# A change to a kernel

A Trainium2 kernel in raw Bass. Each change is traced through the code before it is run; then its result is given, and at the end why.

## The inputs

From the reference program:

~~~python
D_MODEL = 1024
BATCH = 1
SEQ = 256
DEPTH = 1
ATT_HEADS = 8
HEAD_DIM = 64
ATT_WIDTH = ATT_HEADS * HEAD_DIM
MOBA_BLOCK = 256
MOBA_TOPK = 3
MOBA_QCHUNK = 32
REL_BUCKETS = 32
REL_MAX_DIST = 128
SSM_WIDTH = D_MODEL // 2
SSM_GROUP = 16
SSM_GROUPS = SSM_WIDTH // SSM_GROUP
SSM_STATE = 64
DT_MIN = 1e-3
DT_MAX = 1e-1
N_BRANCH = 2
IN_WIDTH = 3 * ATT_WIDTH + SSM_WIDTH + N_BRANCH * D_MODEL
N_EXPERTS = 32
TOP_K = 4
D_FF = D_MODEL
SWIGLU_ALPHA = 1.702
SWIGLU_LIMIT = 7.0
MOE_BLOCK = 256
RMS_EPS = 1e-6
N_MOD = 6
kernel_name = "hybrid_s5_moba_moe_adaln_block"
_drawn_inputs = setup_inputs
def setup_inputs(seed: int = 0) -> dict:
    key = jax.random.key(seed)
    ks = iter(jax.random.split(key, 32))
    f32 = jnp.float32
    L, D, G, P, C = DEPTH, D_MODEL, SSM_GROUPS, SSM_STATE, SSM_GROUP
    def nrm(shape, scale):
        return jax.random.normal(next(ks), shape, f32) * scale
    return {
        "x": nrm((BATCH, SEQ, D), 1.0),
        "c": nrm((BATCH, D), 1.0),
        "rel_bias": nrm((REL_BUCKETS, ATT_HEADS), 0.5),
        "w_ada": nrm((L, D, N_MOD * D), 0.5 * D ** -0.5),
        "b_ada": nrm((L, N_MOD * D), 0.02),
        "g_pre_mix": 1.0 + nrm((L, D), 0.05),
        "g_post_mix": 1.0 + nrm((L, D), 0.05),
        "g_pre_ffn": 1.0 + nrm((L, D), 0.05),
        "g_post_ffn": 1.0 + nrm((L, D), 0.05),
        "w_in": nrm((L, D, IN_WIDTH), D ** -0.5),
        "ssm_a_re": -0.5 + nrm((L, G, P), 0.01),
        "ssm_a_im": math.pi * jnp.arange(P, dtype=f32)[None, None, :] + nrm((L, G, P), 0.01),
        "ssm_log_dt": jax.random.uniform(next(ks), (L, G), f32,
                                         minval=math.log(DT_MIN), maxval=math.log(DT_MAX)),
        "ssm_b_re": nrm((L, G, P, C), (2 * C) ** -0.5),
        "ssm_b_im": nrm((L, G, P, C), (2 * C) ** -0.5),
        "ssm_c_re": nrm((L, G, C, P), (2 * P) ** -0.5 * 4.0),
        "ssm_c_im": nrm((L, G, C, P), (2 * P) ** -0.5 * 4.0),
        "ssm_d": nrm((L, SSM_WIDTH), 1.0),
        "w_glu": nrm((L, SSM_WIDTH, 2 * SSM_WIDTH), SSM_WIDTH ** -0.5),
        "w_ssm_out": nrm((L, SSM_WIDTH, D), SSM_WIDTH ** -0.5),
        "w_att_out": nrm((L, ATT_WIDTH, D), ATT_WIDTH ** -0.5),
        "w_out": nrm((L, D, D), D ** -0.5),
        "w_router": nrm((L, D, N_EXPERTS), D ** -0.5),
        "b_router": nrm((L, N_EXPERTS), 0.01),
        "w_exp_in": nrm((L, N_EXPERTS, D, 2 * D_FF), D ** -0.5),
        "b_exp_in": nrm((L, N_EXPERTS, 2 * D_FF), 0.01),
        "w_exp_out": nrm((L, N_EXPERTS, D_FF, D), D_FF ** -0.5),
        "b_exp_out": nrm((L, N_EXPERTS, D), 0.01),
    }
def setup_inputs(seed=0):
    import zlib
    import numpy as np
    out = dict(_drawn_inputs(seed))
    spreads = {}
    factors = {'g_post_ffn': 4.236,
     'ssm_a_re': 6.972,
     'b_router': 4.014,
     'b_exp_in': 8.0,
     'b_exp_out': 8.0}
    for name, (base, spread) in spreads.items():
        noise = np.random.default_rng([zlib.crc32(name.encode()), seed]).standard_normal(out[name].shape)
        drawn = base * np.exp(spread * noise) if base else spread * noise
        out[name] = __import__('jax').numpy.asarray(drawn.astype(out[name].dtype))
    for name, factor in factors.items():
        out[name] = (out[name] * factor).astype(out[name].dtype)
    return out
~~~

## The kernel

This version passes the check below. Parts that the changes do not touch are left out, as marked.

~~~python
from contextlib import ExitStack
import math
import numpy as np
import concourse.bass as bass
from concourse import mybir
F32 = mybir.dt.float32
F32R = mybir.dt.float32r
I32 = mybir.dt.int32
U32 = mybir.dt.uint32
ALU = mybir.AluOpType
ACT = mybir.ActivationFunctionType
AX = mybir.AxisListType.X
P = 128
D = 1024
T = 256
TT = T // P
KD = D // P
HEADS, HD = 8, 64
AW = HEADS * HD
SW = D // 2
KS = SW // P
GROUPS, GC, GP = 32, 16, 64
ST = GROUPS * GP // P
BUCKETS, MAX_DIST = 32, 128
NE, TOPK, FF = 32, 4, 1024
CAP = {"B": P, "H": P // 2, "Q": P // 4}
UNIT = P // 2
LIMIT, ALPHA = 7.0, 1.702
EPS = 1e-6
MASKED = -1.0e30
NOWHERE = 1000.0
GELU_C = math.sqrt(2.0 / math.pi)
ROUND = 12582912.0
C_ID, C_ONE, C_TRI, C_IOTA = 0, P, 2 * P, 3 * P
C_EVEN = 4 * P
C_ODD = C_EVEN + 1
C_KEY = C_ODD + 1
C_KEYC = C_KEY + NE
C_E = C_KEYC + 1
C_RANK = C_E + 1
C_HALF = C_RANK + NE
C_DIAG = C_HALF + P
C_HOT = C_DIAG + NE
N_HOT = 2 * T - 1
C_QUART = C_HOT + N_HOT
C_N = C_QUART + 2 * P
MIX = ["sc1a", "sc1b", "sh1a", "sh1b", "u", "gt1a", "q", "gt1b", "k", "sh2a", "v", "sh2b", "ga0", "ga1",
       "sc2a", "gs0", "sc2b", "gs1", "gt2a", "glu", "gt2b", "ao", "so", "wo0", "wo1"]
ADA = ["sc1a", "sc1b", "sh1a", "sh1b", "gt1a", "gt1b", "sh2a", "sh2b", "sc2a", "sc2b", "gt2a", "gt2b"]
ADA_BANK = [4, 5, 4, 5, 3, 3, 3, 3, 0, 1, 0, 1]
SPLIT_ADA = 4
ADA_HEAD = {1: 8, 2: 9, 4: 10, 5: 11}
ADA_ROW = {n: 2 * ["sh1", "sc1", "gt1", "sh2", "sc2", "gt2"].index(n[:3]) + (n[3] == "b") for n in ADA}
MIX_SLOTS = 4
PW = 4096
GATHERS = ["B", "QQHH", "HHH", "QBQ", "HHH", "QBQ", "HHH", "QBQ", "HHH", "QBQ", "HQQ"]
KIND = "".join(GATHERS)
FIRST_OF = [sum(map(len, GATHERS[:g])) for g in range(len(GATHERS) + 1)]
GROUP_OF = [g for g, kinds in enumerate(GATHERS) for _ in kinds]
assert len(KIND) == NE and KIND[0] == "B"
WIDTH = [sum(CAP[k] for k in kinds) for kinds in GATHERS]
COLUMN = [sum(CAP[KIND[q]] for q in range(FIRST_OF[GROUP_OF[p]], FIRST_OF[GROUP_OF[p] + 1])
              if "BHQ".index(KIND[q]) < "BHQ".index(KIND[p]) or (KIND[q] == KIND[p] and q < p)) for p in range(NE)]
XE_W = max(WIDTH)
BY_SIZE = [p for kind in "BHQ" for p in range(NE) if KIND[p] == kind]
N_BIG, N_HALF = KIND.count("B"), KIND.count("H")
SLOTS = 15
SLOT_W = 2048
SLOT_AT = [8, 9, 10, 11, 2, 3, 4, 5, 6, 7, 0, 1, 12, 13, 14]
def parts(g):
    n = 512 // WIDTH[g]
    return [(g, k, n) for k in range(0, KD, n)]
ROUNDS = parts(0)
FIRST_ROUNDS = len(ROUNDS)
ROUNDS_AT = {p: [] for p in range(NE)}
for g in range(len(GATHERS) - 1):
    n = -(-len(parts(g + 1)) // len(GATHERS[g]))
    for t in range(len(GATHERS[g])):
        ROUNDS_AT[FIRST_OF[g] + t] = parts(g + 1)[n * t:n * t + n]
        ROUNDS += ROUNDS_AT[FIRST_OF[g] + t]
THROUGH = [sum(r[0] <= g for r in ROUNDS) for g in range(len(GATHERS))]
CHUNK = [sum(2 if q == "B" else 1 for q in KIND[:p]) for p in range(NE + 1)]
LOADS = [(0, "in", k) for k in range(8)] + [(0, "out", k) for k in range(4)] + [(1, "in", k) for k in range(8)]
for p in range(2, NE):
    LOADS += [(p, "in", k) for k in range(8)] + [(p - 1, "out", k) for k in range(4)]
LOADS += [(NE - 1, "out", k) for k in range(4)]
LOAD = {what: n for n, what in enumerate(LOADS)}
PASSES = -(-(T - CAP["Q"]) // UNIT)
FILLS = []
for name in MIX:
    if name in ("glu", "ao"):
        FILLS += [(name, b, "act") for b in range(4)]
    elif name == "so":
        FILLS += [(name, b, "dve") for b in range(4)]
    elif name not in ADA and name[:2] != "wo":
        FILLS += [(name, b, "act") for b in range(2)]
FILLS += [(f"wo{n}", a, "act") for a in range(TT) for n in range(2)]
FILL = {(name, b): f for f, (name, b, _) in enumerate(FILLS)}
def used_up(n):
    return 1 + max(f for f, (name, _, _) in enumerate(FILLS) if name == MIX[n])
def emptied(f):
    who = FILLS[f][2]
    return who, sum(x[2] == who for x in FILLS[:f + 1])
def constants():
    c = np.zeros((P, C_N), np.float32)
# ... lines 106 to 133 left out
class Steps:
    def __init__(self, eng, sem):
        self.eng, self.sem, self.n, self.at = eng, sem, 0, 0
    def do(self, ins):
        ins.then_inc(self.sem, 1)
        self.n += 1
    def settle(self):
        self.eng.wait_ge(self.sem, self.at + self.n)
def build(nc, x, c, rel_bias, w_ada, b_ada, g_pre_mix, g_post_mix, g_pre_ffn, g_post_ffn, w_in,
          ssm_a_re, ssm_a_im, ssm_log_dt, ssm_b_re, ssm_b_im, ssm_c_re, ssm_c_im, ssm_d, w_glu,
          w_ssm_out, w_att_out, w_out, w_router, b_router, w_exp_in, b_exp_in, w_exp_out, b_exp_out,
          const, bias_line, bias_rows, out):
    ctx = ExitStack()
    with ctx:
        def sb(name, shape, dt=F32):
            return ctx.enter_context(nc.sbuf_tensor(name, shape, dt))
        def sem(name):
            return ctx.enter_context(nc.semaphore(name))
        cst = sb("cst", [P, C_HOT])
        xs = sb("xs", [P, TT, D])
        hT = sb("hT", [P, KD, T])
        row_a = sb("row_a", [P, D])
        row_b = sb("row_b", [P, D])
        row_g = sb("row_g", [P, D])
        small = sb("small", [P, 832])
        flag = sb("flag", [P, 8], I32)
        idx = sb("idx", [P, TT, 8], U32)
        order = sb("order", [1, PASSES * NE], I32)
        with ExitStack() as mixer:
            ring = mixer.enter_context(nc.sbuf_tensor("ring", [P, MIX_SLOTS + 2, PW], F32))
            work = mixer.enter_context(nc.sbuf_tensor("work", [P, 19712], F32))
        ring_w = sb("ring_w", [P, SLOTS, SLOT_W])
        xe = sb("xe", [P, 2, KD, XE_W])
        aT = sb("aT", [P, 4, 4, P])
        pickT = sb("pickT", [P, 2, T])
        sel = sb("sel", [P, 2, 2 * P], F32R)
        sb("gap", [P, 512])
        route = sb("route", [P, 2048])
        sb("gap2", [P, 256])
        sb("row_g2_place", [P, D])
        b1_b2 = sb("b1_b2", [P, 2 * D])
        b1_raw, b2_place = b1_b2[:, 0:D], b1_b2[:, D:2 * D]
        y_out = b1_b2[:, :].rearrange("p (c n) -> p c n", c=4)
        b1_hl = sb("b1_hl", [P, D], F32R)
        quart = sb("quart", [P, 2 * P])
        psum = ctx.enter_context(nc.psum_tensor("psum", [P, 8, 512], F32))
        bank = [psum[:, i, :] for i in range(8)]
        bu_re, bu_im = psum[:, 0:2, 0:T], psum[:, 0:2, T:2 * T]
        at = [0]
        def carve(n):
            at[0] += n
            assert at[0] <= 19712
            return work[:, at[0] - n:at[0]]
        ident = cst[:, C_ID:C_ID + P]
        ones = cst[:, C_ONE:C_ONE + P]
# ... lines 189 to 215 left out
        BT = btct[:, 0:1024].rearrange("p (r j s) -> p r j s", r=2, j=4)
        CT = btct[:, 1024:2048].rearrange("p (r j s) -> p r j s", r=2, j=4)
# ... lines 218 to 245 left out
        def routing(n):
            ro[0] += n
            assert ro[0] <= 2048
            return route[:, ro[0] - n:ro[0]]
# ... lines 250 to 254 left out
        pick = routing(2 * TT * XE_W).rearrange("p (b a s) -> p b a s", b=2, a=TT)
# ... lines 256 to 263 left out
        h2 = hT[:, :, :].rearrange("p k t -> p (k t)").rearrange("p (a n) -> p a n", a=TT)
        y_fin = h2
        sm = [0]
        def little(n):
            sm[0] += n
            assert sm[0] <= 832
            return small[:, sm[0] - n:sm[0]]
# ... lines 271 to 293 left out
        w_in_sem = [sem(f"w_in{s}") for s in range(SLOTS)]
# ... lines 295 to 304 left out
        moe_in = sem("moe_in")
# ... lines 306 to 315 left out
        bu_done, bu_read, x_ready, y_done = sem("bu_done"), sem("bu_read"), sem("x_ready"), sem("y_done")
        y_read = sem("y_read")
        s_done, logits_ready, exp_done, probs_ready, p_turned, pT_ready = (
            sem("s_done"), sem("logits_ready"), sem("exp_done"), sem("probs_ready"), sem("p_turned"), sem("pT_ready"))
# ... lines 320 to 335 left out
        acc_ready = sem("acc_ready")
        x_pick, x_gathered, x_in_place, x_up, x_g, x_u, x_th, x_act, x_turned, x_aT, x_y, x_copied, x_done = (
            sem(f"x_{n}") for n in ("pick", "gathered", "in_place", "up", "g", "u", "th", "act", "turned", "aT", "y",
                                    "copied", "done"))
        out_ready, stored = sem("out_ready"), sem("stored")
        def broadcast(vec, n0, n1):
            return vec[0:1, n0:n1].broadcast_to([P, n1 - n0])
        def moe_source(e, which, k):
            if which == "in":
                return w_exp_in[0][e, k * P:(k + 1) * P, :].rearrange("o p n -> (o p) n")
            return w_exp_out[0][e, 2 * k * P:2 * (k + 1) * P, :].rearrange("o (p j) n -> (o p) (j n)", j=2)
        def slot_w(s):
            return ring_w[:, SLOT_AT[s], :]
        def freed(n):
            p, which, k = LOADS[n]
            if (which, k) == ("out", 3):
                return y_ready, p + 1
            s = n % SLOTS
            return w_free[s], sum(m % SLOTS == s and LOADS[m][1:] != ("out", 3) for m in range(n + 1))
        def is_big(p):
            return KIND[p] == "B"
        def act_width(p):
            return 256 if KIND[p] == "Q" else 512
        def acc(a, n):
            return bank[4 + n][:, a * 256:(a + 1) * 256]
        def by_tile(v):
            return v.rearrange("p (m t) -> p m t", m=2)
        def unit(eng, steps):
            steps.do(eng.tensor_tensor(n1, e_re, e_re, ALU.mult))
            steps.do(eng.tensor_tensor(n2, e_im, e_im, ALU.mult))
            steps.settle()
            steps.do(eng.tensor_tensor(n1, n1, n2, ALU.add))
            steps.settle()
            steps.do(eng.tensor_scalar(n1, n1, -0.5, 1.5, ALU.mult, ALU.add))
            steps.settle()
            steps.do(eng.tensor_tensor(e_re, e_re, n1, ALU.mult))
            steps.do(eng.tensor_tensor(e_im, e_im, n1, ALU.mult))
            steps.settle()
        def double(eng, steps, n, tiles):
            def over_t(v):
                v = v[:, tiles]
                return v.rearrange("p (s o) -> p s o", o=1).broadcast_to([P, tiles.stop - tiles.start, n])
# ... lines 378 to 388 left out
        def level(eng, steps, n):
            unit(eng, steps)
            double(eng, steps, n, slice(0, ST))
            steps.do(eng.tensor_tensor(n1, e_re, e_re, ALU.mult))
            steps.do(eng.tensor_tensor(n2, e_im, e_im, ALU.mult))
            steps.settle()
            steps.do(eng.tensor_tensor(e_im, e_re, e_im, ALU.mult))
            steps.settle()
            steps.do(eng.tensor_scalar(e_im, e_im, 2.0, None, ALU.mult))
            steps.do(eng.tensor_tensor(e_re, n1, n2, ALU.subtract))
            steps.settle()
        def slot(s, k):
            return ring[:, s, :].rearrange("p (k n) -> p k n", k=k)
        block = ctx.enter_context(nc.Block())
        @block.sync
        def _(sp):
# ... lines 405 to 427 left out
            for n, name in enumerate(MIX):
# ... lines 429 to 436 left out
                if n >= MIX_SLOTS:
                    before = MIX[n - MIX_SLOTS]
                    if before in ADA:
                        m = ADA.index(before)
                        sp.wait_ge(ada_done if m < SPLIT_ADA else ada_summed, m + 1)
                    else:
                        sp.wait_ge(fill_done, used_up(n - MIX_SLOTS))
                src, k = source(name)
                sp.dma_start(slot(s, k), src.rearrange("(k p) n -> p k n", p=P)).then_inc(slot_in[s], 16)
            def load(n, e):
                _, which, k = LOADS[n]
                if n >= SLOTS:
                    sp.wait_ge(*freed(n - SLOTS))
                sp.dma_start(slot_w(n % SLOTS), moe_source(e, which, k)).then_inc(w_in_sem[n % SLOTS], 16)
            sp.wait_ge(x_ready, 8)
            first = slice(0, 1)
            for n in range(4):
                load(n, first)
            for name, s in (("ao", 1), ("so", 2), ("wo0", 3), ("wo1", 0)):
                assert MIX.index(name) % MIX_SLOTS == s
                sp.wait_ge(fill_done, used_up(MIX.index(name)))
                n = SLOT_AT.index(2 * s)
                load(n, first)
                load(n + 1, first)
            sp.wait_ge(order_ready, 1)
            sp.wait_ge(x1_ready, TT)
            expert_at = {}
            for n in range(12, len(LOADS)):
                p = LOADS[n][0]
                if p and p not in expert_at:
                    expert_at[p] = bass.ds(sp.value_load(order[0:1, p:p + 1], min_val=0, max_val=NE - 1), 1)
                load(n, expert_at[p])
            sp.wait_ge(route_ready, 1)
            more = sp.value_load(flag[0:1, 0:1], min_val=0, max_val=1)
            with sp.If(more > 0):
                with sp.Fori(0, PASSES * NE) as f:
                    sp.wait_ge(x_done, f + 1)
                    e = bass.ds(sp.value_load(order[0:1, bass.ds(f, 1)], min_val=0, max_val=NE - 1), 1)
                    for s in range(12):
                        which, k = ("in", s) if s < 8 else ("out", s - 8)
                        sp.dma_start(slot_w(s), moe_source(e, which, k)).then_inc(w_in_sem[s], 16)
            for a in range(TT):
                sp.wait_ge(out_ready, a + 1)
                sp.dma_start(out[0, a * P:(a + 1) * P, :], xs[:, a, :]).then_inc(stored, 16)
            sp.wait_ge(stored, 16 * TT)
        @block.gpsimd
        def _(pool):
            G = Steps(pool, g_step)
            gtt = pool.tensor_tensor
            def gchain(ins):
                G.do(ins)
                G.settle()
# ... lines 489 to 492 left out
            def root(n, bias):
                gchain(pool.tensor_scalar(ms[:, n:n + 1], ss[:, n:n + 1], 1.0 / D, bias, ALU.mult, ALU.add))
                gtt(rstd[:, n:n + 1], ms[:, n:n + 1], nhalf[:, 0:1], ALU.pow).then_inc(rstd_ready, 1)
# ... lines 496 to 509 left out
            def bias_matrix(h):
                if h >= 2:
                    pool.wait_ge(logits_ready, h - 1)
                else:
                    pool.wait_ge(vcol_ready, 1)
                for a, (lo, hi) in enumerate(((0, P), (P, 3 * P))):
                    src = bass.AP(tensor=bias_rows.tensor, offset=h * P * 512 + T - 1 - a * P,
                                  ap=[[511, P], [1, hi - lo]])
                    pool.dma_start(bias_m[h % 2][:, lo:hi], src).then_inc(bias_in[h % 2], 16)
# ... lines 519 to 547 left out
            for h in range(3, HEADS):
                bias_matrix(h)
            pool.wait_ge(ada_done, len(ADA))
            pool.dma_start(b2all, b_exp_out[0]).then_inc(moe_in, 16)
            pool.dma_start(quart[:, :], const[:, C_QUART:C_N]).then_inc(moe_in, 16)
# ... lines 553 to 573 left out
        def _(pe):
            def arrive(name):
                n = MIX.index(name)
                pe.wait_ge(slot_in[n % MIX_SLOTS], 16 * (n // MIX_SLOTS + 1))
                return n % MIX_SLOTS
            def free_bank(f):
                if f >= 2:
                    who, count = emptied(f - 2)
                    pe.wait_ge(emptied_sem[who], count)
                return bank[4 + f % 2]
# ... lines 584 to 618 left out
            def tokens(name, a, lhs):
                s = MIX.index(name) % MIX_SLOTS
                f = FILL[(name, a)]
                out_b = free_bank(f)
                w = slot(s, 8)
                for k in range(KD):
                    mm = pe.matmul(out_b[:, :], lhs[:, k, a * P:(a + 1) * P], w[:, k, :],
                                   start=k == 0, stop=k == KD - 1)
                mm.then_inc(fill_done, 1)
# ... lines 628 to 700 left out
            def scores(h):
                if h >= 2:
                    pe.wait_ge(pT_ready, h - 1)
                if h == 0:
                    pe.wait_ge(act_emptied, emptied(FILL[("v", 1)])[1])
                r = 64 * (h % 2)
                o = bank[6 + h % 2]
                for a in range(TT):
                    mm = pe.matmul(o[:, a * P:a * P + (a + 1) * P], qT[r:r + 64, h // 2, a * P:(a + 1) * P],
                                   kT[r:r + 64, h // 2, 0:(a + 1) * P], start=True, stop=True,
                                   tile_position=(r, 0))
                mm.then_inc(s_done, 1)
            scores(0)
            scores(1)
            def values(h):
                pe.wait_ge(pT_ready, h + 1)
                if h % 2 == 0 and h >= 2:
                    pe.wait_ge(att_ready, h // 2)
                if h == 0:
                    pe.wait_ge(ada_emptied, 8)
                r = 64 * (h % 2)
                o = bank[3][r:r + 64, 0:T]
                pe.matmul(o, vv[:, 0, h * HD:(h + 1) * HD], pt_m[h % 2][:, 0:T], start=True, stop=False,
                          tile_position=(0, r))
                pe.matmul(o[:, P:T], vv[:, 1, h * HD:(h + 1) * HD], pt_m[h % 2][:, T:3 * P],
                          start=False, stop=True, tile_position=(0, r)).then_inc(pv_done, 1)
# ... lines 727 to 766 left out
            def turn_h2(a):
                pe.wait_ge(normed, TT + a + 1)
                for n in range(2):
                    if a:
                        pe.wait_ge(rT_ready, n + 1)
                    for k in range(4):
                        mm = pe.transpose(bank[6 + n][:, k * P:(k + 1) * P],
                                          h2[:, a, (4 * n + k) * P:(4 * n + k + 1) * P], ident)
                    mm.then_inc(h_turned, 1)
            def logits(a):
                pe.wait_ge(rT_ready, 2 * a + 2)
                for k in range(KD):
                    pe.matmul(bank[a][:, 0:NE], rT[:, k, a * P:(a + 1) * P], wr[:, k, :], start=k == 0, stop=False)
                pe.matmul(bank[a][:, 0:NE], ones[0:1, :], br[:, :], start=False, stop=True).then_inc(logit_done, 1)
            pe.wait_ge(ada_emptied, len(ADA))
            pe.wait_ge(moe_in, 128)
            turn_h2(0)
            logits(0)
            turn_h2(1)
            logits(1)
            pe.wait_ge(mask_ready, 1)
            pe.matmul(bank[3][:, 0:NE], tri, msk[:, 0, :], start=True, stop=True)
            pe.matmul(bank[3][:, NE:2 * NE], ones, msk[:, 0, :], start=True, stop=False)
            pe.matmul(bank[3][:, NE:2 * NE], tri, msk[:, 1, :], start=False, stop=True)
            pe.matmul(bank[3][:, 2 * NE:3 * NE], ones, msk[:, 0, :], start=True, stop=False)
            pe.matmul(bank[3][:, 2 * NE:3 * NE], ones, msk[:, 1, :], start=False, stop=True).then_inc(rank_done, 1)
            def gather(n, out_b):
                g, k0, k_n = ROUNDS[n]
                pe.wait_ge(pick_ready, g + 1)
                w = WIDTH[g]
                for j in range(k_n):
                    k = k0 + j
                    for a in range(TT):
                        mm = pe.matmul(out_b[:, j * w:(j + 1) * w], h2[:, a, k * P:(k + 1) * P], pick[:, g % 2, a, 0:w],
                                       start=a == 0, stop=a == TT - 1)
                mm.then_inc(gathered, 1)
            pe.wait_ge(rg_ready, 1)
            for a in range(TT):
                mm = pe.transpose(bank[2][0:2 * NE, a * P:(a + 1) * P], rg[:, a, :], ident)
            mm.then_inc(rg_turned, 1)
            for n in range(FIRST_ROUNDS):
                gather(n, bank[4 + n])
            pe.wait_ge(pos_ready, 1)
# ... lines 810 to 822 left out
            def begin_sums():
                for a in range(TT):
                    for n in range(4):
                        pe.matmul(acc(a, n), rgT[NE:2 * NE, a * P:(a + 1) * P], b2all[:, 256 * n:256 * n + 256],
                                  start=a == 0, stop=False, skip_group_check=True)
            left = [None]
            def shared_bank(copied, count):
                if left[0]:
                    pe.wait_ge(*left[0])
                left[0] = (copied, count)
                return bank[3]
            def arrived(p, which, k):
                n = LOAD[(p, which, k)]
                pe.wait_ge(w_in_sem[n % SLOTS], 16 * (n // SLOTS + 1))
                return slot_w(n % SLOTS), w_free[n % SLOTS]
            def up(p, h):
                c = CHUNK[p] + h
                if c:
                    pe.wait_ge(u_ready, c)
                if p > 1:
                    pe.wait_ge(y_copied, p - 1)
                if c == 0:
                    pe.wait_ge(perm_read, 1)
                g = GROUP_OF[p]
                pe.wait_ge(xe_in, THROUGH[g])
                rows = xe[:, g % 2, :, COLUMN[p]:COLUMN[p] + CAP[KIND[p]]]
                for k in range(8):
                    w, free = arrived(p, "in", k)
                    for b in range(2):
                        if is_big(p):
                            mm = pe.matmul(bank[b], rows[:, k, :], w[:, FF * b + 512 * h:FF * b + 512 * h + 512],
                                           start=k == 0, stop=False, skip_group_check=True)
                        elif KIND[p] == "H":
                            for n in range(2):
                                mm = pe.matmul(bank[b][64 * n:64 * n + 64, :], rows[:, k, :],
                                               w[:, FF * b + 512 * n:FF * b + 512 * n + 512], start=k == 0, stop=False,
                                               tile_position=(0, 64 * n), skip_group_check=True)
                        else:
                            for n in range(4):
                                mm = pe.matmul(bank[0][32 * n:32 * n + 32, 256 * b:256 * b + 256], rows[:, k, :],
                                               w[:, FF * b + 256 * n:FF * b + 256 * n + 256], start=k == 0 and b == 0, stop=False,
                                               tile_position=(0, 32 * n), skip_group_check=True)
                    if h == 1 or not is_big(p):
                        mm.then_inc(free, 1)
                pe.wait_ge(sel_ready, p + 1)
                for b in range(2):
                    if KIND[p] == "Q":
                        for i in range(2):
                            mm = pe.matmul(bank[0][:, 256 * b:256 * b + 256], sel[:, p % 2, i * P:(i + 1) * P],
                                           b1_hl[:, 512 * b + 256 * i:512 * b + 256 * i + 256], start=False, stop=i == 1,
                                           skip_group_check=True)
                    else:
                        half = slice(64 * h, 64 * h + 64) if is_big(p) else slice(0, P)
                        mm = pe.matmul(bank[b], sel[half, p % 2, 0:P], b1_hl[half, 512 * b:512 * b + 512],
                                       start=False, stop=True, skip_group_check=True)
                mm.then_inc(up_done, 1)
            def turn_act(p, h):
                c = CHUNK[p] + h
                out_b = shared_bank(aT_ready, c + 1)
                pe.wait_ge(act_ready, c + 1)
                for s in range(act_width(p) // 256):
                    for j in range(2):
                        q = 2 * s + j
                        mm = pe.transpose(out_b[:, q * P:(q + 1) * P], act_t[:, c % 2, 256 * s + j:256 * s + 256:2], ident)
                mm.then_inc(act_turned, 1)
# ... lines 888 to 917 left out
            def turn_pick(p):
                out_b = shared_bank(pickT_ready, p + 1)
                pe.wait_ge(pick_g_ready, p + 1)
                for a in range(TT):
                    mm = pe.transpose(out_b[:, a * P:(a + 1) * P], pick_g[:, a, :], ident)
                mm.then_inc(pick_turned, 1)
            def combine(p):
# ... lines 925 to 927 left out
                for a in range(TT):
                    turned = pickT[:, p % 2, a * P:(a + 1) * P]
                    for n in range(4):
# ... lines 931 to 933 left out
                        elif KIND[p] == "H":
                            m = 2 * (n % 2) + n // 2
                            rows = slice(64 * (n % 2), 64 * (n % 2) + 64)
                            mm = pe.matmul(acc(a, m), turned[rows], y_out[rows, c % 4, 256 * (m % 2):256 * (m % 2) + 256],
                                           start=False, stop=p == NE - 1, tile_position=(rows.start, 0), skip_group_check=True)
                        else:
                            rows = slice(32 * n, 32 * n + 32)
                            mm = pe.matmul(acc(a, n), turned[rows], y_out[rows, c % 4, 0:256],
                                           start=False, stop=p == NE - 1, tile_position=(rows.start, 0), skip_group_check=True)
                if p == NE - 1:
                    mm.then_inc(acc_ready, 1)
            gathers = iter(range(FIRST_ROUNDS, len(ROUNDS)))
            pe.wait_ge(b1_ready, 2)
            for p in range(NE):
                up(p, 0)
                if p == 0:
                    begin_sums()
                if p and is_big(p - 1):
                    turn_act(p - 1, 1)
                for s in range(4):
                    if p:
                        down(p - 1, s)
                    if s < len(ROUNDS_AT[p]):
                        n = next(gathers)
                        gather(n, shared_bank(xe_in, n + 1))
                    if s == max(2, len(ROUNDS_AT[p]) - 1):
                        turn_pick(p)
                turn_act(p, 0)
# ... lines 962 to 966 left out
                down(NE - 1, s)
            combine(NE - 1)
            pe.wait_ge(route_ready, 1)
            more = pe.value_load(flag[0:1, 0:1], min_val=0, max_val=1)
            with pe.If(more > 0):
                with pe.Fori(0, PASSES * NE) as f:
                    pe.wait_ge(x_pick, f + 1)
                    for k in range(8):
                        for a in range(TT):
                            pe.matmul(bank[3][:, k * 64:k * 64 + 64], h2[:, a, k * P:(k + 1) * P], pick[:, 0, a, 0:64],
                                      start=a == 0, stop=a == TT - 1)
                    for a in range(TT):
                        mm = pe.transpose(bank[2][:, a * P:(a + 1) * P], pick_g[:, a, :], ident)
                    mm.then_inc(x_gathered, 1)
                    pe.wait_ge(x_in_place, f + 1)
                    for s in range(8):
                        pe.wait_ge(w_in_sem[s], f * 16 + 16 * (sum(n % SLOTS == s for n in range(len(LOADS))) + 1))
                        for b in range(2):
                            for n in range(2):
                                pe.matmul(bank[b][64 * n:64 * n + 64, :], xe[:, 0, s, 0:64],
                                          slot_w(s)[:, FF * b + 512 * n:FF * b + 512 * n + 512], start=s == 0, stop=False,
                                          tile_position=(0, 64 * n), skip_group_check=True)
                    for b in range(2):
                        mm = pe.matmul(bank[b], sel[:, 0, 0:P], b1_hl[:, 512 * b:512 * b + 512], start=False, stop=True,
                                       skip_group_check=True)
                    mm.then_inc(x_up, 1)
                    pe.wait_ge(x_act, f + 1)
                    for s in range(2):
                        for j in range(2):
                            q = 2 * s + j
                            mm = pe.transpose(bank[3][:, q * P:(q + 1) * P], act_t[:, 0, 256 * s + j:256 * s + 256:2], ident)
                    mm.then_inc(x_turned, 1)
                    pe.wait_ge(x_aT, f + 1)
                    for s in range(4):
                        pe.wait_ge(w_in_sem[8 + s], f * 16 + 16 * (sum(n % SLOTS == 8 + s for n in range(len(LOADS))) + 1))
                        for j in range(2):
                            for n in range(2):
                                mm = pe.matmul(bank[2][64 * n:64 * n + 64, :],
                                               aT[:, 0, 2 * (s % 2) + j, 64 * (s // 2):64 * (s // 2) + 64],
                                               slot_w(8 + s)[:, D * j + 512 * n:D * j + 512 * n + 512],
                                               start=s == 0 and j == 0, stop=s == 3 and j == 1, tile_position=(0, 64 * n),
                                               skip_group_check=True)
                    mm.then_inc(x_y, 1)
                    pe.wait_ge(x_copied, f + 1)
# ... lines 1011 to 1018 left out
        def _(act):
# ... lines 1020 to 1041 left out
            for m, dst in enumerate((BT, CT)):
                act.wait_ge(bc_turned, m + 1)
                for r in range(2):
                    last = act.activation(dst[:, r, :, :].rearrange("p j s -> p (j s)"), bank[2 * m + r], ACT.Copy)
                last.then_inc(bc_ready, 1)
            for g in range(4):
                act.wait_ge(h_turned, g + 1)
                act.activation(hT[:, 2 * g:2 * g + 2, :].rearrange("p k t -> p (k t)"), bank[6 + g % 2][:, :],
                               ACT.Copy).then_inc(hT_ready, 1)
            def empty(name, b, dst, func=ACT.Copy, scale=1.0):
                f = FILL[(name, b)]
                act.wait_ge(fill_done, f + 1)
                act.activation(dst, bank[4 + f % 2][:, :], func, scale=scale).then_inc(act_emptied, 1)
            def two(view, b):
                return view[:, 2 * b:2 * b + 2, :].rearrange("p k t -> p (k t)")
# ... lines 1057 to 1066 left out
            def pair_out(j):
                act.wait_ge(pv_done, 2 * j + 2)
                act.activation(attT[:, j, :], bank[3][:, 0:T], ACT.Copy).then_inc(att_ready, 1)
# ... lines 1070 to 1096 left out
            def square_x1(n):
                act.wait_ge(x1_ready, n + 1)
                act.activation(junk, xs[:, n, :], ACT.Square, accum_out=ss[:, n:n + 1]).then_inc(x1_squares, 1)
                act.wait_ge(x1_squares, n + 1)
# ... lines 1101 to 1112 left out
            def turned(a):
                for n in range(2):
                    act.wait_ge(h_turned, 4 + 2 * a + n + 1)
                    act.activation(rT[:, 4 * n:4 * n + 4, a * P:(a + 1) * P],
                                   bank[6 + n].rearrange("p (k t) -> p k t", k=4), ACT.Copy).then_inc(rT_ready, 1)
# ... lines 1118 to 1131 left out
            def rows_in(n, in_b):
                act.wait_ge(gathered, n + 1)
                g, k0, k_n = ROUNDS[n]
                act.activation(xe[:, g % 2, k0:k0 + k_n, 0:WIDTH[g]],
                               in_b[:, 0:k_n * WIDTH[g]].rearrange("p (k s) -> p k s", k=k_n), ACT.Copy).then_inc(xe_in, 1)
            def gate_tanh(p, h):
                act.wait_ge(g_ready, CHUNK[p] + h + 1)
                w = act_width(p)
                act.activation(th_c[:, 0:w], g_c[:, 0:w], ACT.Tanh, scale=ALPHA / 2).then_inc(gate_th, 1)
            def act_in(p, h):
                c = CHUNK[p] + h
                act.wait_ge(act_turned, c + 1)
                w = act_width(p)
                act.activation(aT[:, c % 4, :, :].rearrange("p q s -> p (q s)")[:, 0:w], bank[3][:, 0:w], ACT.Copy
                               ).then_inc(aT_ready, 1)
            def pick_in(p):
                act.wait_ge(pick_turned, p + 1)
                act.activation(pickT[:, p % 2, :], bank[3][:, 0:T], ACT.Copy).then_inc(pickT_ready, 1)
            def y_in(p):
                act.wait_ge(y_ready, p + 1)
                for n in range(2 if is_big(p) else 1):
                    w = act_width(p)
                    last = act.activation(y_out[:, (CHUNK[p] + n) % 4, 0:w], bank[(2, 0)[n]][:, 0:w], ACT.Copy)
                last.then_inc(y_copied, 1)
            for n in range(FIRST_ROUNDS):
                rows_in(n, bank[4 + n])
# ... lines 1158 to 1190 left out
        def _(dve):
            V = Steps(dve, v_step)
            tt, ts, stt = dve.tensor_tensor, dve.tensor_scalar, dve.scalar_tensor_tensor
            def chain(ins):
                V.do(ins)
                V.settle()
# ... lines 1197 to 1205 left out
            for k in range(KD // 2):
                last = ts(cond_b[:, k, :], ones, cond_c[:, KD // 2 + k:KD // 2 + k + 1], None, ALU.mult)
            last.then_inc(cond_ready, 1)
            V.do(ts(lam, are, -1e-4, None, ALU.min))
            chain(tt(theta, aim, ldt, ALU.mult))
# ... lines 1211 to 1215 left out
            for cc in (6.28125, c2, rest - c2):
                chain(stt(theta, m1, -cc, theta, ALU.mult, ALU.add))
            ts(theta, theta, 3.1415925, -3.1415925, ALU.min, ALU.max).then_inc(theta_ready, 1)
            dve.wait_ge(sine_ready, 3)
            chain(tt(ec, ec, ec, ALU.mult))
# ... lines 1221 to 1241 left out
            def over_c(v):
                return v.rearrange("p (s o) -> p s o", o=1).broadcast_to([P, ST, GC])
            for r, (a, b, op) in enumerate(((0, 1, ALU.subtract), (1, 0, ALU.add))):
                V.do(tt(b_tmp, b_in[:, a, :, :], over_c(zre), ALU.mult))
                chain(tt(b_tmp2, b_in[:, b, :, :], over_c(zim), ALU.mult))
                for g in range(2):
                    rows = slice(64 * g, 64 * g + 64)
                    last = tt(b_bar[rows, r, :, GC * g:GC * g + GC], b_tmp[rows], b_tmp2[rows], op)
                    if r == 0 or g == 0:
                        chain(last)
            last.then_inc(bc_padded, 1)
            for r in range(2):
                for g in range(2):
                    last = ts(c_pad[:, r, :, 64 * g:64 * g + 64], c_in[:, r, :, :], cst[:, C_EVEN + g:C_EVEN + g + 1],
                              1.0 if r == 0 else -1.0, ALU.mult, ALU.mult)
            last.then_inc(bc_padded, 1)
            def sum_ada(n):
                name = ADA[n]
# ... lines 1260 to 1272 left out
            def empty_ada(n):
                name = ADA[n]
                src = bank[ADA_BANK[n]]
                dve.wait_ge(ada_done, n + 1)
                v = slice(512 * (name[3] == "b"), 512 * (name[3] == "b") + 512)
                if name[:2] == "sh":
                    dve.tensor_copy(row_b[:, v], src).then_inc(ada_emptied, 1)
                    return
                row, g_in = {"sc1": (row_a, g_pre_in), "gt1": (row_g, g_mix_in), "sc2": (row_a, g_ffn_in),
                             "gt2": (row_g2, g_post_in)}[name[:3]]
                dve.wait_ge(g_in, 16)
                stt(row[:, v], src, 1.0 if name[:2] == "sc" else 0.0, row[:, v], ALU.add, ALU.mult).then_inc(ada_emptied, 1)
            sum_ada(0)
            sum_ada(1)
# ... lines 1287 to 1291 left out
            for a in range(TT):
                last = stt(xs[:, a, :], xs[:, a, :], rstd[:, a:a + 1], row_a[:, :], ALU.mult, ALU.mult)
            last.then_inc(scaled, 1)
            dve.wait_ge(scaled, 1)
            def shift(half):
                dve.wait_ge(ada_done, 3 + half)
                v = slice(512 * half, 512 * half + 512)
                V.do(tt(xs[:, 0, v], xs[:, 0, v], bank[4 + half], ALU.add))
                tt(xs[:, 1, v], xs[:, 1, v], bank[4 + half], ALU.add).then_inc(normed, 1)
# ... lines 1301 to 1313 left out
            def skip(j):
                dve.wait_ge(y_done, 2 * j + 2)
                stt(uT[:, j, :], uT[:, j, :], dcol[:, j:j + 1], bank[2][:, 0:T],
                    ALU.mult, ALU.add).then_inc(y_read, 1)
            tp3 = by_tile(tp)
            for n in range(8):
# ... lines 1320 to 1337 left out
                for m in range(2):
                    decay = rho[:, 2 * n + m:2 * n + m + 1].broadcast_to([P, T])
                    for z in (zr, zi):
                        v = z[:, m * T:(m + 1) * T]
                        last = dve.tensor_tensor_scan(v, decay, v, 0.0, ALU.mult, ALU.add)
                        if m == 0 or z is zr:
                            V.do(last)
                last.then_inc(z_ready, 1)
                dve.wait_ge(z_ready, n + 1)
                if n % 2 == 0:
# ... lines 1348 to 1351 left out
            def gelu():
                skip(3)
                dve.wait_ge(y_read, 4)
                chain(tt(gt_, yv, yv, ALU.mult))
                chain(ts(gt_, gt_, 0.044715, 1.0, ALU.mult, ALU.add))
                tt(gt_, gt_, yv, ALU.mult).then_inc(gelu_in, 1)
# ... lines 1358 to 1396 left out
            dve.wait_ge(x_again, 16 * TT)
            dve.wait_ge(ada_emptied, len(ADA))
            for a in range(TT):
                dve.wait_ge(rstd_ready, TT + 2 * a + 1)
# ... lines 1401 to 1404 left out
                chain(stt(h2[:, a, :], xs[:, a, :], rstd[:, a:a + 1], row_a[:, :], ALU.mult, ALU.mult))
                tt(h2[:, a, :], h2[:, a, :], row_b[:, :], ALU.add).then_inc(normed, 1)
            def largest(a):
                dve.wait_ge(logit_done, a + 1)
                chain(dve.tensor_copy(lgr[:, a, :], bank[a][:, 0:NE]))
                chain(dve.max(top[:, a, :], lgr[:, a, :]))
                V.do(dve.max_index(idx[:, a, :], top[:, a, :], lgr[:, a, :]))
                ts(ms2[:, a:a + 1], top[:, a, 0:1], -1.0, None, ALU.mult).then_inc(top_ready, 1)
# ... lines 1413 to 1417 left out
            def by_choice(v):
                return v[:, :, 0:TOPK].rearrange("p a (j o) -> p a j o", o=1).broadcast_to([P, TT, TOPK, NE])
# ... lines 1420 to 1439 left out
            def picked():
                V.settle()
                dve.sem_inc(pick_ready, 1)
# ... lines 1443 to 1465 left out
            def spread(v, n):
                return v.rearrange("p (o s) -> p o s", o=1).broadcast_to([P, n, v.shape[1]])
# ... lines 1468 to 1483 left out
            def pick_gates(p):
                if p:
                    dve.wait_ge(pick_turned, p)
                for a in range(TT):
                    row, gate = rowp[:, a, p:p + 1], gatp[:, a, p:p + 1]
                    cap = CAP[KIND[p]]
                    last = ts(pick_g[:, a, :].rearrange("p (o s) -> p o s", s=cap), spread(iota[:, 0:cap], P // cap), row, gate,
                              ALU.is_equal, ALU.mult)
                    if a == 0:
                        V.do(last)
                last.then_inc(pick_g_ready, 1)
            def select(p):
                if p >= 2:
                    dve.wait_ge(up_done, CHUNK[p - 1])
                mask = {"B": ones, "H": cst[:, C_HALF:C_HALF + P], "Q": quart[:, :]}[KIND[p]]
                ts(sel[:, p % 2, 0:mask.shape[1]], mask, pos[:, p:p + 1], None, ALU.mult).then_inc(sel_ready, 1)
            def chunk(p, h):
# ... lines 1501 to 1506 left out
                ts(g, bank[0][:, 0:w], LIMIT, None, ALU.min).then_inc(g_ready, 1)
                ts(u, bank[0][:, 256:512] if KIND[p] == "Q" else bank[1], LIMIT, -LIMIT, ALU.min, ALU.max).then_inc(u_ready, 1)
                dve.wait_ge(g_ready, c + 1)
                dve.wait_ge(u_ready, c + 1)
# ... lines 1511 to 1532 left out
            with dve.If(more > 0):
# ... lines 1534 to 1543 left out
                with dve.Fori(0, PASSES * NE) as f:
# ... lines 1545 to 1552 left out
                    ts(g_c, bank[0], LIMIT, None, ALU.min).then_inc(x_g, 1)
                    ts(u_c, bank[1], LIMIT, -LIMIT, ALU.min, ALU.max).then_inc(x_u, 1)
                    dve.wait_ge(x_u, 2 * f + 1)
                    stt(u_c, u_c, 1.0, g_c, ALU.add, ALU.mult).then_inc(x_u, 1)
# ... lines 1557 to 1570 left out
_INS = ["x", "c", "rel_bias", "w_ada", "b_ada", "g_pre_mix", "g_post_mix", "g_pre_ffn", "g_post_ffn", "w_in",
        "ssm_a_re", "ssm_a_im", "ssm_log_dt", "ssm_b_re", "ssm_b_im", "ssm_c_re", "ssm_c_im", "ssm_d", "w_glu",
        "w_ssm_out", "w_att_out", "w_out", "w_router", "b_router", "w_exp_in", "b_exp_in", "w_exp_out", "b_exp_out"]
def kernel(**inputs):
# ... lines 1575 to 1578 left out
    for name in _INS:
        a = np.ascontiguousarray(inputs[name])
        arrays[f"in_{name}"] = a
        args.append(nc.dram_tensor(f"in_{name}", a.shape, mybir.dt.from_np(a.dtype), kind="ExternalInput").ap())
    arrays["in_const"] = constants()
    args.append(nc.dram_tensor("in_const", (P, C_N), F32, kind="ExternalInput").ap())
    args.append(nc.dram_tensor("bias_line", (HEADS, N_HOT), F32, kind="Internal").ap())
    args.append(nc.dram_tensor("bias_rows", (HEADS, P, 512), F32, kind="Internal").ap())
    args.append(nc.dram_tensor("out_0", (1, T, D), F32, kind="ExternalOutput").ap())
# ... lines 1588 to 1591 left out
~~~

## The check

Each version is built for the chip and then run in the instruction-level simulator with its race detector on. The run must end, and the outputs must be finite and agree with the reference within bounds. A version can fail by a data race, a semaphore race, a deadlock, NaN or inf, wrong values, a read of memory that it has not written, or a refusal by the build. The simulator fills memory that was never written with NaN and refuses most reads of bytes that still belong to an earlier tile.

## Change 1, to the kernel above

~~~diff
--- before.py
+++ after.py
@@ -64,9 +64,9 @@
 XE_W = max(WIDTH)
 BY_SIZE = [p for kind in "BHQ" for p in range(NE) if KIND[p] == kind]
 N_BIG, N_HALF = KIND.count("B"), KIND.count("H")
-SLOTS = 15
+SLOTS = 14
 SLOT_W = 2048
-SLOT_AT = [8, 9, 10, 11, 2, 3, 4, 5, 6, 7, 0, 1, 12, 13, 14]
+SLOT_AT = [8, 9, 10, 11, 2, 3, 4, 5, 6, 7, 0, 1, 12, 13]
 def parts(g):
     n = 512 // WIDTH[g]
     return [(g, k, n) for k in range(0, KD, n)]
@@ -342,10 +342,13 @@
             return vec[0:1, n0:n1].broadcast_to([P, n1 - n0])
         def moe_source(e, which, k):
             if which == "in":
-                return w_exp_in[0][e, k * P:(k + 1) * P, :].rearrange("o p n -> (o p) n")
+                return w_exp_in[0][e, k * P:(k + 2) * P, :].rearrange("o (p j) n -> (o p) (j n)", j=2)
             return w_exp_out[0][e, 2 * k * P:2 * (k + 1) * P, :].rearrange("o (p j) n -> (o p) (j n)", j=2)
         def slot_w(s):
             return ring_w[:, SLOT_AT[s], :]
+        def arrivals(n):
+            s = n % SLOTS
+            return 16 * sum(m % SLOTS == s and not (LOADS[m][1] == "in" and LOADS[m][2] % 2) for m in range(n + 1))
         def freed(n):
             p, which, k = LOADS[n]
             if (which, k) == ("out", 3):
@@ -445,6 +448,17 @@
                 sp.dma_start(slot(s, k), src.rearrange("(k p) n -> p k n", p=P)).then_inc(slot_in[s], 16)
             def load(n, e):
                 _, which, k = LOADS[n]
+                if which == "in":
+                    if k % 2:
+                        return
+                    if n >= SLOTS:
+                        sp.wait_ge(*freed(n - SLOTS))
+                        sp.wait_ge(*freed(n + 1 - SLOTS))
+                    s = SLOT_AT[n % SLOTS]
+                    assert SLOT_AT[(n + 1) % SLOTS] == s + 1
+                    sp.dma_start(ring_w[:, s:s + 2, :].rearrange("p s n -> p (s n)"), moe_source(e, which, k)
+                                 ).then_inc(w_in_sem[n % SLOTS], 16)
+                    return
                 if n >= SLOTS:
                     sp.wait_ge(*freed(n - SLOTS))
                 sp.dma_start(slot_w(n % SLOTS), moe_source(e, which, k)).then_inc(w_in_sem[n % SLOTS], 16)
@@ -472,9 +486,12 @@
                 with sp.Fori(0, PASSES * NE) as f:
                     sp.wait_ge(x_done, f + 1)
                     e = bass.ds(sp.value_load(order[0:1, bass.ds(f, 1)], min_val=0, max_val=NE - 1), 1)
-                    for s in range(12):
-                        which, k = ("in", s) if s < 8 else ("out", s - 8)
-                        sp.dma_start(slot_w(s), moe_source(e, which, k)).then_inc(w_in_sem[s], 16)
+                    for s in range(0, 8, 2):
+                        at = SLOT_AT[s]
+                        sp.dma_start(ring_w[:, at:at + 2, :].rearrange("p s n -> p (s n)"), moe_source(e, "in", s)
+                                     ).then_inc(w_in_sem[s], 16)
+                    for s in range(8, 12):
+                        sp.dma_start(slot_w(s), moe_source(e, "out", s - 8)).then_inc(w_in_sem[s], 16)
             for a in range(TT):
                 sp.wait_ge(out_ready, a + 1)
                 sp.dma_start(out[0, a * P:(a + 1) * P, :], xs[:, a, :]).then_inc(stored, 16)
@@ -790,6 +807,9 @@
             pe.matmul(bank[3][:, NE:2 * NE], tri, msk[:, 1, :], start=False, stop=True)
             pe.matmul(bank[3][:, 2 * NE:3 * NE], ones, msk[:, 0, :], start=True, stop=False)
             pe.matmul(bank[3][:, 2 * NE:3 * NE], ones, msk[:, 1, :], start=False, stop=True).then_inc(rank_done, 1)
+            def h2_part(a, k):
+                first = 2 * P * (k // 2) + k % 2
+                return h2[:, a, first:2 * P * (k // 2 + 1):2]
             def gather(n, out_b):
                 g, k0, k_n = ROUNDS[n]
                 pe.wait_ge(pick_ready, g + 1)
@@ -797,7 +817,7 @@
                 for j in range(k_n):
                     k = k0 + j
                     for a in range(TT):
-                        mm = pe.matmul(out_b[:, j * w:(j + 1) * w], h2[:, a, k * P:(k + 1) * P], pick[:, g % 2, a, 0:w],
+                        mm = pe.matmul(out_b[:, j * w:(j + 1) * w], h2_part(a, k), pick[:, g % 2, a, 0:w],
                                        start=a == 0, stop=a == TT - 1)
                 mm.then_inc(gathered, 1)
             pe.wait_ge(rg_ready, 1)
@@ -833,7 +853,8 @@
                 return bank[3]
             def arrived(p, which, k):
                 n = LOAD[(p, which, k)]
-                pe.wait_ge(w_in_sem[n % SLOTS], 16 * (n // SLOTS + 1))
+                led = k - k % 2 if which == "in" else k
+                pe.wait_ge(w_in_sem[LOAD[(p, which, led)] % SLOTS], arrivals(LOAD[(p, which, led)]))
                 return slot_w(n % SLOTS), w_free[n % SLOTS]
             def up(p, h):
                 c = CHUNK[p] + h
@@ -973,14 +994,16 @@
                     pe.wait_ge(x_pick, f + 1)
                     for k in range(8):
                         for a in range(TT):
-                            pe.matmul(bank[3][:, k * 64:k * 64 + 64], h2[:, a, k * P:(k + 1) * P], pick[:, 0, a, 0:64],
+                            pe.matmul(bank[3][:, k * 64:k * 64 + 64], h2_part(a, k), pick[:, 0, a, 0:64],
                                       start=a == 0, stop=a == TT - 1)
                     for a in range(TT):
                         mm = pe.transpose(bank[2][:, a * P:(a + 1) * P], pick_g[:, a, :], ident)
                     mm.then_inc(x_gathered, 1)
                     pe.wait_ge(x_in_place, f + 1)
                     for s in range(8):
-                        pe.wait_ge(w_in_sem[s], f * 16 + 16 * (sum(n % SLOTS == s for n in range(len(LOADS))) + 1))
+                        led = s - s % 2
+                        last = max(n for n in range(len(LOADS)) if n % SLOTS == led)
+                        pe.wait_ge(w_in_sem[led], f * 16 + arrivals(last) + 16)
                         for b in range(2):
                             for n in range(2):
                                 pe.matmul(bank[b][64 * n:64 * n + 64, :], xe[:, 0, s, 0:64],
@@ -998,7 +1021,8 @@
                     mm.then_inc(x_turned, 1)
                     pe.wait_ge(x_aT, f + 1)
                     for s in range(4):
-                        pe.wait_ge(w_in_sem[8 + s], f * 16 + 16 * (sum(n % SLOTS == 8 + s for n in range(len(LOADS))) + 1))
+                        last = max(n for n in range(len(LOADS)) if n % SLOTS == 8 + s)
+                        pe.wait_ge(w_in_sem[8 + s], f * 16 + arrivals(last) + 16)
                         for j in range(2):
                             for n in range(2):
                                 mm = pe.matmul(bank[2][64 * n:64 * n + 64, :],
~~~

### Trace

1. The hunks, in order.
- Constants: `SLOTS` goes from 15 to 14, and `SLOT_AT` loses its last entry. This shapes `ring_w`, `w_in_sem`, `w_free`.
- `moe_source` "in": one source now covers 2P rows, as `(p j) n` with j=2. `arrivals(n)` is new.
- `load`: even "in" k loads two adjacent ring places with one DMA; odd k returns.
- The `sp.Fori` body: four paired loads and four single ones.
- `h2_part`: a stride-2 column slice of `h2`, used in `gather` and in the extra-pass gather.
- `arrived`, extra-pass waits: thresholds from `arrivals`, pairs on the leader's semaphore.
- Not edited: the list of `sb(...)` allocations that follows `ring_w`.

2. Do pairs always fall on adjacent places? In `LOADS`, expert 0 "in" starts at 0, "out" at 8, expert 1 "in" at 12, expert 2 "in" at 20, then every 12, and the last outs are 380..383. Every "in" run starts even, so an even k has an even n and an even n % 14. `SLOT_AT` pairs are (8,9), (10,11), (2,3), (4,5), (6,7), (0,1), (12,13). The assertion `SLOT_AT[(n + 1) % SLOTS] == s + 1` holds for each.

3. First trips. `for n in range(4)` issues n=0 into places 8,9 and n=2 into 10,11. "ao": index(2)=4, so load 4 fills 2,3, the two halves of mixer ring slot 1. "so": index(4)=6 fills 4,5. "wo0": index(6)=8, loads 8 and 9 (out) fill 6 and 7. "wo1": index(0)=10, loads 10 and 11 fill 0 and 1. Each is behind its `fill_done` wait. n=12 fills 12,13 after `x1_ready`; n=13 returns.

4. Does the recycling wait cover both halves? n=14 (expert 1, k=2) waits for `freed(0)` = `w_free[0]` at 1 and `freed(1)` = `w_free[1]` at 1. PE still increments `free` for every "in" k, odd ones included, and `freed` counts every "in" m. A middle trip: n=32 (expert 3, k=0) waits for load 18 (expert 1, k=6, slot 4) and load 19 (slot 5). Both are consumed in `up(1, 0)`, before `up(3, 0)`, so no cycle arises. The last outs, 380..383, wait for 366..369, all earlier in PE's order. Closed.

5. Could one semaphore count two DMAs in flight? The Trainium skill's DMA page warns that early engine completions of a second DMA can fill such a count. Here the next DMA on slot s is issued only after the earlier use of s was freed by a consumer that had waited for its arrival. For leader n=14, `arrivals(14)` counts m=0 and 14: 32. Load 9 is the first on `w_in_sem[9]`: 16. Load 23 (expert 2, k=3) adds nothing there and is excluded. Extra pass: `arrivals(last) + 16 + 16*f`; even slots never hold an odd "in", and excluded odd ones add zero. It balances.

6. Does the contraction still match? Place k now holds, at partition p, row 256*(k//2)+2p+(k%2). `h2_part(a, k)` starts at `2 * P * (k // 2) + k % 2`, step 2, up to 256*(k//2+1), giving 128 columns with the same indices. For k=7: first 769, end 1024, last 1023. The stationary operand stays on dim 0 with one free step, which is legal. The router still uses `rT` with its own `wr`. Closed.

7. What else depends on the size of `ring_w`? `ring` and `work` are closed before it is allocated, so the later tensors reuse their bytes. Words per partition from the start of `ring`: `ring` is 6*4096=24576, `work` is 24576..44288. `XE_W` is 192 (QBQ = 32+128+32).
Before: `ring_w` ends 30720, `xe` 33792, `aT` 35840, `pickT` 36352, `sel` 36864, `gap` 37376, `route` 39424, `gap2` 39680, `row_g2_place` 40704, `b1_b2` 42752, `b1_hl` 43776, `quart` 44032.
After: everything behind `ring_w` is 2048 lower. `route` is 35328..37376, `row_g2_place` 37632..38656, `b1_b2` 38656..40704, `b1_hl` ..41728, `quart` ..41984. Space only shrinks, so no refusal for room.

8. Is this shift harmless? `sb("gap", ...)`, `sb("gap2", ...)` and `sb("row_g2_place", [P, D])` bind no name. Nobody can address them through those calls; they serve as reservations over bytes of `work`. The carve of `row_g2` is in the left-out lines, so its offset cannot be read. The name and width D indicate that it sits at 39680..40704, the old reservation. `carve` counts within `work`, which begins after `ring` and has not moved. The reservation moved and the data did not.

9. Which tensor lies there now? `b1_b2` is 38656..40704, so its second half `b2_place` = `b1_b2[:, D:2D]` is 39680..40704: exactly the old `row_g2_place`. `y_out` chunks 2 and 3 are those same words.

10. Follow the early writer. Pool runs `pool.wait_ge(ada_done, len(ADA))`, then `pool.dma_start(b2all, b_exp_out[0])`. The binding of `b2all` is left out; `b2_place` is bound visibly and has that width. DVE runs, for "gt2b", `dve.wait_ge(ada_done, n + 1)` with n=11, then `stt(row[:, v], src, ..., row[:, v], ...)` with row = `row_g2`. Both start from `ada_done` = 12. DVE's completion signal is `ada_emptied`, and the printed Pool lines do not wait for it. The DMA into `b2_place` and DVE's read and write of `row_g2` share the partitions of `b2all` (rows 32 to 63, since `rgT[NE:2 * NE]` contracts with it), and nothing printed orders them.

11. Would it survive if `b2all` were elsewhere? `y_in` writes `y_out[:, (CHUNK[p] + n) % 4, ...]`; CHUNK[2] is 3, so expert 1 writes chunk 2 on ACT, over all partitions. `row_g2` holds the gain and gate for the final norm, used after `acc_ready`. That would be ordered but corrupt.

12. Other moved tensors filled early: `quart` is now 41728..41984, formerly the start of `b2_place`, which was already overwritable at that same `ada_done` point if `b2all` is there. `route` now starts 2048 words earlier and `gap` guards 34816..35328 instead of 36864..37376; the old `gap` words are now the end of `route`. Their mixer occupant is left out, so no separate verdict is formed, but it adds a second exposure.

13. Weighing. The paired loads, counts and strided gather all check out. The risk is the unadjusted layout behind `ring_w`: the placeholder for `row_g2` slid away from the carve. The earliest forecast fault is the unordered `b2all` DMA against DVE's `row_g2` update, a data race; next is corrupt data from `y_out` over `row_g2`. The remaining doubt is the unseen bindings.

Verdict before the run: it fails with a data race (chance of passing: 14 in 100).

### Result

The version failed with a data race.

~~~text
RaceCondition: Single-core race (core 0)
WRITE(work) without proper synchronization with prior op WRITE(b1_b2) that updates moe_in to 16, but this WRITE only waited on moe_in >= 0. The prior op is SDMA packets on SWDGE queue 0 (qPoolDynamic) engines 0,1,2,3,4,5,6,7,8,9,10,11,12,13,14,15 (#10 on engine 0).
Prior Instruction I-2375 :  PL DMACopy wait:S[y_done]>=8 out=[dt.float32@b1_b2_set:[[2048, 32], [512, 2], [1, 512]]] in=[dt.float32@in_b_exp_in_set:[[1024, 64], [1, 1], [1, 512]]] queue=qPoolDynamic mode=Copy oob_is_err=True cce_op=AluOpType.bypass single_packet=False ant_dge_precooked=False  update:S[moe_in]+=16
Current Instruction I-7160 : ACT Activation wait:S[p_turned]>=1 out=[dt.float32@work_set+14336:[[19712, 128], [1, 384]]] in=[dt.float32@psum_set+3072:[[4096, 128], [1, 384]], 0, 1, 0] func=ActivationFunctionType.Copy  update:S[pT_ready]++1
~~~

## Trying a fix

Step 7 found the shift behind this, but the pair reported is neither step 10's nor step 11's. The prior DMA, waiting for `y_done` at 8, writes 1024 words of `b1_b2` on 32 partitions from its start: `b1_raw`. ACT then writes 384 words at word 14336 of `work`, likely `pt_m`, waiting only for `p_turned` at 1. `work` starts at 24576, so ACT writes 38912..39296. With `SLOTS = 14`, `b1_raw` is 38656..39680 and covers them; with 15 it was 40704..41728. The repair can put every later tensor back on its old bytes, including `row_g2_place`, `route` and both gaps. A reservation of one `SLOT_W` directly behind `ring_w` does that in one place. Waiting on `moe_in` would mend only this pair.

~~~diff
--- before.py
+++ after.py
@@ -164,4 +164,5 @@
             work = mixer.enter_context(nc.sbuf_tensor("work", [P, 19712], F32))
         ring_w = sb("ring_w", [P, SLOTS, SLOT_W])
+        sb("ring_gap", [P, SLOT_W])
         xe = sb("xe", [P, 2, KD, XE_W])
         aT = sb("aT", [P, 4, 4, P])
~~~

The reservation takes 28672..30720, so `xe` starts at 30720 again, `b1_raw` at 40704 and `quart` ends at 44032, as in the passing kernel. The space total equals the earlier one. The 14 slots, paired loads, `arrivals` counts and strided `h2_part` stay. A second fault in them could have been hidden, since the run stopped in the attention part, but steps 2 to 6 recount as sound. That leaves a small risk. Chance of passing: 90 in 100.

The patched version passed the check.

The pass confirms that the reported overlap is gone and that the paired loads, `arrivals` counts and `h2_part` pass with 14 slots; the patched version was not run on a chip. The patch cures the fault by placement and adds no wait. The try grants too much when it says that waiting on `moe_in` "would mend only this pair". Such a wait would order the two writes, but ACT would then write attention data over `b1_raw` words that the DMA had just filled, and the biases would be lost unless they had been read before. The lines that read `b1_raw` are left out. It gives up the 2048 words per partition that dropping a slot had freed. That `pt_m` is the ACT target remains a guess at a left-out binding, marked likely.

## Why change 1 failed

Two tensors may share bytes only if the last access to the old one on the same bytes is ordered before the first write to the new one there. The message shows that this order was missing: the DMA's write to `b1_b2`, waiting for `y_done` at 8, is the prior op and ACT's write to `work` comes after it; ACT had waited for `moe_in` only at 0, so the two writes were not ordered the other way round either.

Before the change no such order was needed for this pair. The words that ACT writes lay under `route`, clear of `b1_raw`. The gaps behind `ring_w` only hold space at the right offsets while the sizes allocated before them, that of `ring_w` included, add up to what they were placed for.

A chip could be harmed: ACT's data can overwrite biases, or the late DMA can overwrite attention data. The Trainium skill's DMA page says only the full completion count shows that data has landed.

The trace in hindsight. The verdict was right. Step 7 and step 8 decided it: the 2048-word shift and "The reservation moved and the data did not".

The pair was not the reported one. Step 13 names as the "earliest forecast fault" the "unordered `b2all` DMA against DVE's `row_g2` update"; the run met the load of `b1_raw` against an ACT write first. Step 12 looked for other moved tensors that are filled early and passed over `b1_raw`.

Steps 8 to 11 guessed the places of `row_g2` and `b2all` from left-out bindings, and the runs do not settle that second fault. If real, the patched version removes it, since `row_g2_place` returns to 39680..40704. The pass in the simulator supports steps 2 to 6 on paired loads, counts and gather. The extra passes run only where `more > 0`, and the result does not show whether they ran, so their counts in step 5 rest on the recount.

To carry over. When an allocation that precedes tensors laid over a freed buffer changes size, recompute every later offset against that buffer. Then check each early write into a moved tensor, by a DMA or by an engine, against the buffer's remaining reads and writes on the same bytes.
